# A change to a kernel

A Trainium2 kernel in raw Bass. Each change is traced through the code before it is run; then its result is given, and at the end why.

## The inputs

From the reference program:

~~~python
D_MODEL = 1024
BATCH = 1
SEQ = 256
DEPTH = 2
N_META = 16
D_MIX = D_MODEL
POOL_WIDTH = D_MIX // 4
POOL_WINDOWS = (2, 4, 8, 16)
POOL_GROUP = POOL_WIDTH // len(POOL_WINDOWS)
CONV_WIDTH = D_MIX // 4
CONV_K = 3
GLA_WIDTH = D_MIX // 2
GLA_HEADS = 4
GLA_DV = GLA_WIDTH // GLA_HEADS
GLA_DK = GLA_DV // 2
GLA_KW = GLA_HEADS * GLA_DK
GLA_GATE_RANK = 16
GLA_TAU = 16.0
GLA_CHUNK = 64
D_FF = 2816
FFN_RESID = 0.5
EPS = 1e-6
PROJ_SIZES = (POOL_WIDTH, CONV_WIDTH, CONV_WIDTH, CONV_WIDTH, GLA_KW, GLA_KW, GLA_WIDTH, GLA_GATE_RANK, GLA_WIDTH)
D_PROJ = sum(PROJ_SIZES)
kernel_name = 'hymba_pool_conv_gla_macaron_block'
_drawn_inputs = setup_inputs
def setup_inputs(seed: int = 0) -> dict:
    key = jax.random.key(seed)
    ks = jax.random.split(key, 22)
    f32 = jnp.float32
    nrm = lambda k, shape, s: jax.random.normal(k, shape, f32) * s
    gain = lambda k, shape: 1.0 + 0.02 * jax.random.normal(k, shape, f32)
    return {
        'x': nrm(ks[0], (BATCH, SEQ, D_MODEL), 1.0),
        'meta': nrm(ks[1], (N_META, D_MODEL), 1.0),
        'ffn1_pre': gain(ks[2], (DEPTH, D_MODEL)),
        'ffn1_post': gain(ks[3], (DEPTH, D_MODEL)),
        'ffn1_wg': nrm(ks[4], (DEPTH, D_MODEL, D_FF), D_MODEL ** -0.5),
        'ffn1_wu': nrm(ks[5], (DEPTH, D_MODEL, D_FF), D_MODEL ** -0.5),
        'ffn1_wd': nrm(ks[6], (DEPTH, D_FF, D_MODEL), D_FF ** -0.5),
        'mix_pre': gain(ks[7], (DEPTH, D_MODEL)),
        'mix_post': gain(ks[8], (DEPTH, D_MODEL)),
        'w_in': nrm(ks[9], (DEPTH, D_MODEL, D_PROJ), D_MODEL ** -0.5),
        'pool_w': nrm(ks[10], (DEPTH, len(POOL_WINDOWS), POOL_GROUP, POOL_GROUP), POOL_GROUP ** -0.5),
        'pool_scale': gain(ks[11], (DEPTH, POOL_WIDTH)),
        'conv_w': nrm(ks[12], (DEPTH, CONV_K, CONV_WIDTH), CONV_K ** -0.5),
        'gla_w2': nrm(ks[13], (DEPTH, GLA_GATE_RANK, GLA_KW), GLA_GATE_RANK ** -0.5),
        'gla_b2': nrm(ks[14], (DEPTH, GLA_KW), 0.01),
        'gla_norm': gain(ks[15], (DEPTH, GLA_WIDTH)),
        'w_out': nrm(ks[16], (DEPTH, D_MIX, D_MODEL), D_MIX ** -0.5),
        'ffn2_pre': gain(ks[17], (DEPTH, D_MODEL)),
        'ffn2_post': gain(ks[18], (DEPTH, D_MODEL)),
        'ffn2_wg': nrm(ks[19], (DEPTH, D_MODEL, D_FF), D_MODEL ** -0.5),
        'ffn2_wu': nrm(ks[20], (DEPTH, D_MODEL, D_FF), D_MODEL ** -0.5),
        'ffn2_wd': nrm(ks[21], (DEPTH, D_FF, D_MODEL), D_FF ** -0.5),
    }
def setup_inputs(seed=0):
    import zlib
    import numpy as np
    out = dict(_drawn_inputs(seed))
    spreads = {}
    factors = {'ffn1_post': 3.232,
     'mix_post': 2.691,
     'pool_scale': 12.181,
     'gla_b2': 8.0,
     'gla_norm': 13.593,
     'ffn2_pre': 4.072,
     'ffn2_post': 16.417}
    for name, (base, spread) in spreads.items():
        noise = np.random.default_rng([zlib.crc32(name.encode()), seed]).standard_normal(out[name].shape)
        drawn = base * np.exp(spread * noise) if base else spread * noise
        out[name] = __import__('jax').numpy.asarray(drawn.astype(out[name].dtype))
    for name, factor in factors.items():
        out[name] = (out[name] * factor).astype(out[name].dtype)
    return out
~~~

## The kernel

This version passes the check below. Parts that the changes do not touch are left out, as marked.

~~~python
from contextlib import ExitStack
import numpy as np
import concourse.bass as bass
from concourse import mybir
ALU = mybir.AluOpType
ACT = mybir.ActivationFunctionType
F32 = mybir.dt.float32
F32R = mybir.dt.float32r
I32 = mybir.dt.int32
U32 = mybir.dt.uint32
P = 128
NMETA = 16
D = 1024
KT = D // P
# ... lines 15 to 19 left out
RING = 4
# ... lines 21 to 52 left out
def trunk(nc, x, meta, ffn1_pre, ffn1_post, ffn1_wg, ffn1_wu, ffn1_wd, mix_pre, mix_post, w_in,
# ... lines 54 to 56 left out
    T = SEQ + NMETA
    DEPTH = w_in.shape[0]
    TAIL = T - 2 * P
    FFN_UNITS = 2 * GROUPS + 4 * len(DOWN_K)
    phases = []
    u0 = 0
    for layer in range(DEPTH):
        for kind in ("ffn1", "mix", "ffn2"):
            last = layer == DEPTH - 1
            phases.append(dict(
                kind=kind, layer=layer, u0=u0, b=len(phases),
                f=2 * layer + (kind == "ffn2"),
                m=layer,
                t_in=NMETA if last and kind == "ffn2" else 0,
                t_out=NMETA if last and kind != "ffn1" else 0))
            u0 += MIX_UNITS if kind == "mix" else FFN_UNITS
    NB = len(phases)
# ... lines 74 to 78 left out
    with ctx:
        def sb(name, shape, dt=F32):
            return ctx.enter_context(nc.sbuf_tensor(name, shape, dt))
        def sem(name):
            return ctx.enter_context(nc.semaphore(name))
# ... lines 84 to 87 left out
        last_gain = nc.alloc_sbuf_tensor_at("last_gain", [P, D], F32, offset=nc.sbuf_base - 4 * KT * T)
        f = sb("f", [P, KT, T])
        out_tok = nc.alloc_sbuf_tensor_at("out_tok", [P, 2, D], F32, offset=nc.sbuf_base - 4 * KT * T)
# ... lines 91 to 99 left out
        eps = sb("eps", [P, 1])
# ... lines 101 to 106 left out
        mean4 = sb("mean4", [P, T // 4])
        root4 = sb("root4", [P, T // 4])
        stats = mean4[:, 0:24].rearrange("p (t n) -> p t n", t=2)
        moments, last_ms, last_rms, last_inv = (mean4[:, 24 + 4 * i:28 + 4 * i].rearrange("p (t n) -> p t n", t=2)
# ... lines 111 to 132 left out
        x_tok = place("x_tok", [P, 2, D])
        meta_tok = place("meta_tok", [NMETA, D])
# ... lines 135 to 140 left out
        la = place("la", [P, 2, T])
# ... lines 142 to 166 left out
        ps = ctx.enter_context(nc.psum_tensor("ps", [P, 8, 512], F32))
# ... lines 168 to 182 left out
        ends_tr = sem("ends_tr")
        staged = [sem(f"staged{i}") for i in range(4)]
        par_ready = sem("par_ready")
# ... lines 186 to 190 left out
        pre_root = sem("pre_root")
        pre_inv = sem("pre_inv")
        pre_bc = sem("pre_bc")
        r_pre_out = sem("r_pre_out")
        post_root = sem("post_root")
        post_inv = sem("post_inv")
        post_bc = sem("post_bc")
        eps_set = sem("eps_set")
        dve = sem("dve")
        gate_ready = sem("gate_ready")
        silu_done = sem("silu_done")
        up_evac = sem("up_evac")
        hid_mul = sem("hid_mul")
        hid_hi_ready = sem("hid_hi_ready")
        hid_lo_ready = sem("hid_lo_ready")
        pair_out = sem("pair_out")
        sq_pair = sem("sq_pair")
        sq_used = sem("sq_used")
        ss_post = sem("ss_post")
        done_out = sem("done_out")
        last_gain_in = sem("last_gain_in")
# ... lines 212 to 217 stand in the diff
        tile_done = sem("tile_done")
        z_mm = sem("z_mm")
        z_out = sem("z_out")
        lt_step = sem("lt_step")
        dec_arg = sem("dec_arg")
        dec_exp = sem("dec_exp")
        q_dec = sem("q_dec")
        k_dec = sem("k_dec")
        job_mm = sem("job_mm")
        vt_mm = sem("vt_mm")
        act_out = sem("act_out")
        inv_exp = sem("inv_exp")
        cp_out = sem("cp_out")
        g_silu = sem("g_silu")
        pool_win = sem("pool_win")
        pool_own = sem("pool_own")
# ... lines 234 to 240 left out
        o_root = sem("o_root")
        o_inv = sem("o_inv")
# ... lines 243 to 267 left out
        def load_rows(eng, name, src, per, landed):
            r0 = C[name][0]
            if name == "conv_w":
                by_tile = src.rearrange("l j (a p) -> (l j a) p", p=P)
            else:
                by_tile = src.rearrange("l (a p) -> (l a) p", p=P)
# ... lines 274 to 278 left out
        def squares(blk, pair):
            if phases[blk]["kind"] == "mix":
                return sq_odd if pair % 2 else sq_even
            return sq_all[:, 2 * pair:2 * pair + 2]
        def spread(ph_t0, n):
            w = (T - ph_t0) // 4
            src = ps[:, 4:8, 0:w]
            return src if n == 1 else src.unsqueeze(1).to_broadcast([P, n, 4, w])
# ... lines 287 to 292 left out
        def _(sp):
            def load(slot, value, *copies):
                sp.wait_ge(unit_lo, value)
                for dst, src in copies:
                    sp.dma_start(dst, src).then_inc(raw_in[slot], 16)
            def first_unit():
                wg, wu, _ = weights(phases[0])
                dst = raw[:, 0].rearrange("p (s k n) -> p s k n", s=2, k=4)
                sp.dma_start(meta_tok[:, :], meta).then_inc(x_in[0], 16)
                for half in range(2):
                    cols, ks = slice(half * 512, half * 512 + 512), slice(2 * half, 2 * half + 2)
                    for tt in range(2):
                        sp.dma_start(x_tok[:, tt, cols], x[0, tt * P:(tt + 1) * P, cols]).then_inc(x_in[half], 16)
                    if half:
                        sp.dma_start(dst[:, 0, ks], wg[:, ks, 0:256]).then_inc(raw_in[0], 16)
                    sp.dma_start(dst[:, 1, ks], wu[:, ks, 0:256]).then_inc(raw_in[0] if half else first_in, 16)
            def other_rows():
                for name, src, per in rows[1:]:
                    load_rows(sp, name, src, per, par_in)
# ... lines 312 to 322 left out
            for ph in phases:
                u0, layer = ph["u0"], ph["layer"]
                if ph["kind"] != "mix":
                    wg, wu, wd = weights(ph)
                    def up_unit(j, value, cols):
                        slot = (u0 + j) % RING
                        dst = raw[:, slot].rearrange("p (s k n) -> p s k n", s=2, k=4)
                        ks = slice(4 * (j % 2), 4 * (j % 2) + 4)
                        load(slot, value, (dst[:, 0], wg[:, ks, cols]), (dst[:, 1], wu[:, ks, cols]))
# ... lines 332 to 342 left out
                    if ph["b"] == NB - 1:
                        for half in range(2):
                            k0, cols = 0, slice(half * 512, half * 512 + 512)
                            for j, nk in enumerate(LAST_K):
                                u = u0 + UP_UNITS + len(LAST_K) * half + j
                                dst = raw[:, u % RING, 0:nk * 512].rearrange("p (k n) -> p k n", k=nk)
                                hk = nk // 2
                                load(u % RING, u + 1, (dst[:, 0:hk], wd[:, k0:k0 + hk, cols]),
                                     (dst[:, hk:nk], wd[:, k0 + hk:k0 + nk, cols]))
                                k0 += nk
                            if half == 0:
                                sp.wait_ge(unit_used, u0 + UP_UNITS + RING)
                                sp.dma_start(last_gain[:, :], ffn2_post[layer:layer + 1, :].to_broadcast([P, D]))\
                                  .then_inc(last_gain_in, 16)
                        continue
                    with sp.Fori(0, KT // 2) as i:
                        k0 = 0
                        for j, nk in enumerate(DOWN_K):
                            slot = (u0 + UP_UNITS + j) % RING
                            dst = raw[:, slot, 0:nk * 256].rearrange("p (k n) -> p k n", k=nk)
                            cols = bass.ds(i * 256, 256)
                            load(slot, i * 4 + (u0 + UP_UNITS + j + 1),
                                 (dst[:, 0:3], wd[:, k0:k0 + 3, cols]), (dst[:, 3:nk], wd[:, k0 + 3:k0 + nk, cols]))
                            k0 += nk
                else:
                    wi = w_in[layer].rearrange("(k p) n -> p k n", p=P)
                    wo = w_out[layer].rearrange("(k p) n -> p k n", p=P)
                    def block_unit(j, w, k0, nk, c0, n):
                        slot = (u0 + j) % RING
                        dst = raw[:, slot, 0:nk * n].rearrange("p (k n) -> p k n", k=nk)
                        half = nk // 2
                        load(slot, u0 + j + 1, (dst[:, 0:half], w[:, k0:k0 + half, c0:c0 + n]),
                             (dst[:, half:nk], w[:, k0 + half:k0 + nk, c0:c0 + n]))
# ... lines 376 to 381 left out
            for n, (tt, half) in enumerate(((0, 0), (0, 1), (1, 0), (1, 1))):
                cols = slice(half * 512, half * 512 + 512)
                sp.wait_ge(staged[n], 1)
                sp.dma_start(out[0, tt * P:(tt + 1) * P, cols], out_tok[:, tt, cols]).then_inc(done_out, 16)
            sp.wait_ge(done_out, 64)
        @block.scalar
        def _(act):
            dummies = iter(range(tables.shape[1]))
            def load_table(function):
                n = next(dummies)
                act.activation(tables[:, n:n + 1], ones[:, 0:1], function)
            act.dma_start(cst[:, 0:P], consts[:, 0:P]).then_inc(ident_in, 16)
            load_rows(act, *rows[0], gain_in)
            act.dma_start(raw[:, 0, 0:512].rearrange("p (k n) -> p k n", k=2), weights(phases[0])[0][:, 0:2, 0:256])\
               .then_inc(first_in, 16)
            act.wait_ge(ones_set, 1)
            load_table(ACT.Copy)
            def high(slot, n, arrived, free):
                act.wait_ge(raw_in[slot], arrived)
                act.wait_ge(unit_used, free)
# ... lines 402 to 407 stand in the diff
                    act.activation(x_hi[:, kk, t0:T], h[:, kk, t0:T], ACT.Copy,
                                   scale=col(gain, layer, kk)).then_inc(xh_ready, 1)
                    act.activation(f[:, kk, t0:T], h[:, kk, t0:T], ACT.Square).then_inc(sq_ready, 1)
            def pair_evac(blk, pair, bank, t0, sem_, count):
                src = ps[:, bank:bank + 2, 0:T - t0]
                mix = phases[blk]["kind"] == "mix"
                if pair < 3:
                    act.wait_ge(sem_, count)
                    if pair == 2 and mix:
                        act.wait_ge(sq_used, 2 * phases[blk]["m"] + 1)
                    dst = squares(blk, pair)
                    act.activation(dst[:, :, t0:T], src, ACT.Square).then_inc(sq_pair, 1)
                    act.activation(f[:, 2 * pair:2 * pair + 2, t0:T], src, ACT.Copy).then_inc(pair_out, 1)
                else:
                    if mix:
                        act.wait_ge(sq_used, 2 * phases[blk]["m"] + 2)
                    dst = squares(blk, 3)
                    act.wait_ge(tile_done, blk + 1)
                    act.activation(dst[:, 0, t0:T], src[:, 0], ACT.Square).then_inc(sq_pair, 1)
                    act.wait_ge(sem_, count)
                    act.activation(dst[:, 1, t0:T], src[:, 1], ACT.Square).then_inc(sq_pair, 1)
            def high_x(kk):
                act.wait_ge(h_ready, kk + 1)
                act.activation(x_hi[:, kk, :], h[:, kk, :], ACT.Copy, scale=col("ffn1_pre", 0, kk)).then_inc(xh_ready, 1)
            def first_high(half):
                tiles = lambda w: w[:, 0].rearrange("p (s n) -> p s n", s=2)[:, :, 512 * half:512 * half + 512]
                if half:
                    act.wait_ge(raw_in[0], 32)
                else:
                    act.wait_ge(first_in, 32)
                act.activation(tiles(w_hi), tiles(raw), ACT.Copy).then_inc(unit_hi if half else first_hi, 1)
            first_high(0)
            act.wait_ge(par_ready, 1)
            for kk in range(4):
                high_x(kk)
            first_high(1)
            for kk in range(4, KT):
                high_x(kk)
            high_unit(1, UNIT)
# ... lines 447 to 453 stand in the diff
                    split_h(bnd, {"ffn1": "ffn1_pre", "mix": "mix_pre", "ffn2": "ffn2_pre"}[ph["kind"]], layer, t0)
                else:
# ... lines 456 to 463 stand in the diff
                if ph["kind"] != "mix":
                    fi = ph["f"]
                    def group(parity, ua, i4, i32, idx, dst, first=False):
                        high(ua % RING, UNIT, i32 + 32 * (ua // RING + 1), i4 + (ua + 1))
                        if first:
                            load_table(ACT.Silu)
                        act.wait_ge(gate_ready, idx)
                        act.activation(gate[:, parity, :, t0:T], gate[:, parity, :, t0:T], ACT.Silu)\
                           .then_inc(silu_done, 1)
                        high((ua + 1) % RING, UNIT, i32 + 32 * ((ua + 1) // RING + 1), i4 + (ua + 2))
                        act.wait_ge(hid_mul, idx)
                        act.activation(dst, up[:, parity, :, t0:T], ACT.Copy).then_inc(hid_hi_ready, 1)
                    group(0, u0 + RING, 0, 0, GROUPS * fi + 1, hid_hi[:, 0:2, t0:T], first=True)
                    with act.Fori(0, GROUPS // 2) as i:
                        for g in (1, 2):
                            group(g % 2, u0 + 2 * g + RING, i * 4, i * 32, i * 2 + (GROUPS * fi + g + 1),
                                  hid_hi[:, bass.ds(i * 4 + 2 * g, 2), t0:T])
                    d0 = u0 + UP_UNITS
# ... lines 482 to 497 stand in the diff
                                high_unit(u, DOWN_K[j] * 256)
                            elif j < 3 and bnd < NB - 1:
                                high_unit(u, UNIT)
                        pair_evac(bnd, pair, 4 + 2 * (pair % 2), t0, unit_used, last_of(ph, UP_UNITS + 4 * pair + 3))
                else:
                    m, t1 = ph["m"], ph["t_out"]
                    def ahead(j):
                        high_unit(u0 + j, UNIT)
                    def decays(j):
                        act.wait_ge(dec_arg, JOBS * m + j + 1)
                        n = T if j < TAILED or j == JOBS - 1 else 2 * P
                        if j == 0:
                            act.activation(inv_dec[:, :, :], dec[:, 0], ACT.Exp, scale=-1.0 / TAU).then_inc(inv_exp, 1)
                            act.wait_ge(inv_exp, m + 1)
                        act.activation(dec[:, j % 2, :, 0:n], dec[:, j % 2, :, 0:n], ACT.Exp, scale=1.0 / TAU)\
                           .then_inc(dec_exp, 1)
                    def scores_out(j):
                        act.wait_ge(job_mm, JOBS * m + j + 1)
                        bank = job_bank(j)
                        if j < JOBS - 2:
                            bs = 2 * BASE << (j - 1)
                            hf = bs // 2
                            for o in range(0, P, bs):
                                src = ps[o:o + hf, bank:bank + 2, 0:4 * hf].rearrange("p r (g t) -> p r g t", g=4)
                                dst = s_all[o:o + hf, :, :, o + hf:o + bs].rearrange("p c (a r) t -> p r (c a) t", r=2)
                                last = act.activation(dst, src, ACT.Copy)
                        elif j == JOBS - 2:
                            last = act.activation(
                                s_all[:, 0, :, P:2 * P].rearrange("p (a r) t -> p r a t", r=2),
                                ps[:, bank:bank + 2, 0:2 * P].rearrange("p r (a t) -> p r a t", a=2), ACT.Copy)
                        else:
                            for c, at in ((0, 2 * P), (1, P)):
                                src = ps[:, bank:bank + 2, 2 * TAIL * c:2 * TAIL * (c + 1)]
                                last = act.activation(
# ... lines 532 to 538 stand in the diff
                    act.activation(lt[:, :, :], lt[:, :, :], ACT.Exp, scale=-1.0).then_inc(lt_step, 1)
                    act.wait_ge(lt_step, 3 * m + 2)
                    act.activation(lt[:, :, :], lt[:, :, :], ACT.Ln, bias=1.0).then_inc(lt_step, 1)
                    ahead(4)
                    ahead(5)
                    act.wait_ge(unit_used, last_of(ph, 2))
                    act.activation(v[:, 0:2, :], ps[:, 6:8, 0:T], ACT.Copy).then_inc(v_out, 1)
                    decays(0)
                    decays(1)
                    ahead(6)
                    act.wait_ge(unit_used, last_of(ph, 3))
                    act.activation(v[:, 2:4, :], ps[:, 0:2, 0:T], ACT.Copy).then_inc(v_out, 1)
                    act.activation(la[:, 1, :], r_pre[:, :], ACT.Square).then_inc(r2_out, 1)
                    ahead(7)
                    decays(2)
                    act.wait_ge(vt_mm, m + 1)
# ... lines 555 to 558 left out
                    for ch in range(2):
                        act.activation(v_tok[:, ch, :], ps[:, ch, :], ACT.Copy, scale=r_tok[:, ch:ch + 1])
                    act.activation(v_tok[0:TAIL, 2, :], ps[0:TAIL, 6, :], ACT.Copy, scale=r_tok[0:TAIL, 2:3])\
# ... lines 562 to 567 left out
                    scores_out(4)
                    decays(6)
                    ahead(9)
                    act.wait_ge(cp_out, MASKED * m + MASKED)
                    for o in range(0, P, 32):
                        last = act.activation(s_all[o:o + 32, :, :, o:o + 32].rearrange("p c (a r) t -> p r (c a) t", r=2),
                                              s_c[o:o + 32], ACT.Copy)
                    last.then_inc(act_out, 1)
                    decays(7)
                    scores_out(5)
                    ahead(10)
                    def high_y(dst, src, **kw):
                        act.activation(dst, src, ACT.Copy, **kw).then_inc(y_hi, 1)
                    act.wait_ge(pool_mm, m + 1)
                    for a in range(2):
                        high_y(yq_hi[:, a, :], ps[:, 2 + a, 0:T], scale=col("pool_scale", layer, a))
# ... lines 584 to 590 stand in the diff
                    for p_ in range(2):
# ... lines 592 to 599 stand in the diff
                        act.activation(g_out[:, 2 * n:2 * n + 2, :], g_out[:, 2 * n:2 * n + 2, :], ACT.Silu)\
                           .then_inc(g_silu, 1)
                        if n == 0:
                            ahead(12)
                    for a in range(4):
                        act.wait_ge(y_ready, 6 * m + a + 3)
# ... lines 606 to 612 stand in the diff
                    ahead(16)
                    pair_evac(bnd, 2, 4, t1, half_done, m + 1)
                    pair_evac(bnd, 3, 6, t1, unit_used, last_of(ph, 13))
# ... lines 616 to 623 stand in the diff
            def mark(ins):
                ins.then_inc(dve, 1)
                own[0] += 1
                return own[0]
            def low(slot, n, count):
                v_.wait_ge(unit_hi, count)
                v_.tensor_tensor(w_lo[:, slot, 0:n], raw[:, slot, 0:n], f32(w_hi[:, slot, 0:n]), ALU.subtract)\
                  .then_inc(unit_lo, 1)
            def low_unit(u, n):
                low(u % RING, n, u + 1)
            def tok(r, a, t0):
                return r[:, t0:T].unsqueeze(1).to_broadcast([P, a, T - t0])
            def new_h(bnd, post, pre, layer, layer_pre, t0):
                def low_x(kk):
                    v_.wait_ge(xh_ready, 8 * bnd + kk + 1)
                    v_.scalar_tensor_tensor(x_lo[:, kk, t0:T], h[:, kk, t0:T], col(pre, layer_pre, kk),
                                            f32(x_hi[:, kk, t0:T]), ALU.mult, ALU.subtract).then_inc(xl_ready, 1)
                c = {}
                def scale(kk, n):
                    v_.wait_ge(pair_out, 4 * (bnd - 1) + kk // 2 + 1)
                    fq = f[:, kk, t0:T].rearrange("p (j t) -> p j t", j=4) if n == 1 else \
                        f[:, kk:kk + 2, t0:T].rearrange("p k (j t) -> p k j t", j=4)
                    c[kk] = c[kk + n - 1] = mark(v_.tensor_tensor(fq, fq, spread(t0, n), ALU.mult))
                def add(kk):
                    v_.wait_ge(dve, c[kk])
                    v_.scalar_tensor_tensor(h[:, kk, t0:T], f[:, kk, t0:T], col(post, layer, kk),
                                            h[:, kk, t0:T], ALU.mult, ALU.add).then_inc(h_ready, 1)
                v_.wait_ge(post_bc, bnd)
                for kk in range(KT):
                    if kk < 2:
                        scale(kk, 1)
                    elif kk % 2 == 0:
                        scale(kk, 2)
# ... lines 657 to 663 stand in the diff
                    w4 = T // 4
                    for j in range(4):
                        rows_ = slice(32 * j, 32 * j + NMETA)
# ... lines 667 to 676 stand in the diff
                    low_unit(d0 + j, LAST_K[j % len(LAST_K)] * 512)
                def gained(tt, half):
                    cols = slice(half * 512, half * 512 + 512)
                    return v_.scalar_tensor_tensor(out_tok[:, tt, cols], ps[:, 4 + 2 * half + tt, :], 0.5,
                                                   last_gain[:, cols], ALU.mult, ALU.mult)
                for j in range(RING, len(LAST_K) + RING):
                    low_last(j)
                v_.wait_ge(last_gain_in, 16)
                v_.wait_ge(unit_used, d0 + len(LAST_K) + RING)
                for tt in range(2):
                    v_.bn_stats(stats[:, tt, 0:6], ps[:, 4 + tt, :])
                    gained(tt, 0)
                for j in range(len(LAST_K) + RING, 2 * len(LAST_K)):
                    low_last(j)
                for tt in range(2):
                    v_.wait_ge(tok_mm, tt + 1)
                    c = mark(v_.bn_stats(stats[:, tt, 6:12], ps[:, 6 + tt, :]))
                    v_.wait_ge(dve, c)
                    c = mark(v_.bn_aggr(moments[:, tt, :], stats[:, tt, :]))
                    v_.wait_ge(dve, c)
                    v_.scalar_tensor_tensor(last_ms[:, tt, 0:1], moments[:, tt, 0:1], moments[:, tt, 0:1],
# ... lines 698 to 705 stand in the diff
                        v_.scalar_tensor_tensor(out_tok[:, tt, cols], out_tok[:, tt, cols], last_inv[:, tt, 0:1],
                                                ps[:, 2 * tt + half, :], ALU.mult, ALU.add)\
                          .then_inc(staged[2 * tt + half], 1)
            def other_parameters():
                v_.wait_ge(ends_tr, 1 + KT + 1)
                c = mark(v_.tensor_copy(par[:, n_first:n_rows], ps[:, 6, T + n_first:T + n_rows]))
                v_.wait_ge(dve, c)
                for name in ("ffn1_post", "ffn2_post"):
                    cs = slice(C[name][0], C[name][0] + DEPTH * KT)
                    last = v_.tensor_scalar(par[:, cs], par[:, cs], 0.5, None, ALU.mult)
                c = mark(last)
                v_.wait_ge(dve, c)
                v_.sem_inc(par_ready, 1)
            v_.memset(ones[:, :], 1.0).then_inc(ones_set, 1)
            v_.memset(eps[:, :], EPS).then_inc(eps_set, 1)
            for _ in range(RING):
# ... lines 722 to 731 left out
                  .then_inc(unit_lo if half else first_lo, 1)
            v_.wait_ge(ends_tr, 1)
            v_.tensor_copy(par[:, 0:n_first], ps[:, 7, T:T + n_first]).then_inc(par_ready, 1)
            def low_x(kk):
                v_.wait_ge(xh_ready, kk + 1)
                v_.scalar_tensor_tensor(x_lo[:, kk, :], h[:, kk, :], col("ffn1_pre", 0, kk),
                                        f32(x_hi[:, kk, :]), ALU.mult, ALU.subtract).then_inc(xl_ready, 1)
            for kk in range(KT):
                v_.wait_ge(ends_tr, kk + 2)
                v_.tensor_copy(h[:, kk, :], ps[:, kk, 0:T]).then_inc(h_ready, 1)
                if kk == 3:
                    first_low(0)
            first_low(1)
            for kk in range(4):
                low_x(kk)
            low_unit(1, UNIT)
# ... lines 748 to 754 stand in the diff
            for ph in phases:
                u0, layer, bnd, t0 = ph["u0"], ph["layer"], ph["b"], ph["t_in"]
                low_unit(u0 + 3, UNIT)
                if ph["kind"] != "mix":
                    fi = ph["f"]
                    def group(parity, ua, i4, idx, first=False):
                        low(ua % RING, UNIT, i4 + (ua + 1))
                        if first:
                            v_.wait_ge(r_pre_out, bnd + 1)
                        v_.wait_ge(unit_used, i4 + (ua + 2))
                        v_.wait_ge(hid_lo_ready, idx)
                        bank = 4 * parity
                        v_.tensor_tensor(gate[:, parity, :, t0:T], ps[:, bank:bank + 2, 0:T - t0],
                                         tok(r_pre, 2, t0), ALU.mult).then_inc(gate_ready, 1)
                        v_.tensor_tensor(up[:, parity, :, t0:T], ps[:, bank + 2:bank + 4, 0:T - t0],
# ... lines 770 to 793 left out
                    t_end = t0
                else:
                    m, t_end = ph["m"], ph["t_out"]
# ... lines 797 to 800 left out
                    def exponents(j):
# ... lines 802 to 805 left out
                        if j == 0:
                            bb = by_block(b, BASE, T)
                            c = mark(v_.tensor_tensor(mid[:, :, :], bb[:, :, :, 0], bb[:, :, :, BASE - 1], ALU.add))
# ... lines 809 to 841 left out
                    def take_scores(j):
                        v_.wait_ge(job_mm, JOBS * m + j + 1)
                        bank = job_bank(j)
                        src = ps[:, bank:bank + 2, 0:P].rearrange("p r (g t) -> p r g t", g=4)
                        if j:
                            v_.wait_ge(cp_out, MASKED * m + j)
                        last = v_.copy_predicated(
                            s_c[:, :, :, :], mask(j, P, 32).unsqueeze(1).unsqueeze(1).to_broadcast([P, 2, 4, 32]), src)
# ... lines 850 to 855 left out
                    def low_y(n, kk, src):
                        v_.wait_ge(y_hi, 8 * m + n)
                        hi, lo = (yq_hi, yq_lo) if kk < 4 else (x_hi, x_lo)
                        v_.tensor_tensor(lo[:, kk, :], src, f32(hi[:, kk, :]), ALU.subtract).then_inc(y_lo, 1)
                    def out_of_psum(name, dst, bank, used, by=r_pre):
                        v_.wait_ge(unit_used, last_of(ph, used))
                        v_.tensor_tensor(dst, ps[:, bank:bank + 2, 0:T], tok(by, 2, 0), ALU.mult).then_inc(m_evac, 1)
                    v_.wait_ge(z_mm, m + 1)
                    for a in range(2):
                        last = v_.tensor_scalar(la[:, a, :], ps[:, 4 + a, 0:T], col("gla_b2", layer, a),
# ... lines 866 to 873 left out
                    c = mark(v_.scalar_tensor_tensor(flat(la), flat(la), 0.0, flat(lt), ALU.min, ALU.subtract))
                    v_.wait_ge(dve, c)
                    for a in range(2):
                        c = mark(v_.tensor_tensor_scan(b[:, a, :], ones[:, 0:T], la[:, a, :], 0.0, ALU.mult, ALU.add))
# ... lines 878 to 907 left out
                    out_of_psum("cc", c_cu[:, :, :], 2, 6, by=la[:, 1, :])
# ... lines 909 to 916 left out
                    v_.tensor_tensor(z_pad[:, :, 2:2 + T], ps[:, 0:2, 0:T], c_cu[:, :, :], ALU.mult).then_inc(m_evac, 1)
                    v_.wait_ge(m_evac, EVACS * m + OUT["cu"])
                    for a in range(2):
                        c = mark(v_.tensor_scalar(c_cu[:, a, :], z_pad[:, a, 2:2 + T], col("conv_w", layer, 4 + a),
                                                  None, ALU.mult))
                    for j in (1, 0):
                        for a in range(2):
                            v_.wait_ge(dve, c - 1)
                            c = mark(v_.scalar_tensor_tensor(c_cu[:, a, :], z_pad[:, a, j:j + T],
                                                             col("conv_w", layer, 2 * j + a), c_cu[:, a, :],
                                                             ALU.mult, ALU.add))
                    for a in range(2):
                        v_.wait_ge(dve, c - 1 + a)
                        v_.tensor_tensor(c_cu[:, a, :], c_cu[:, a, :], c_b[:, a, :], ALU.mult).then_inc(y_ready, 1)
                    ahead(10)
                    for a in range(2):
# ... lines 933 to 940 stand in the diff
                                                       g_out[:, a, :], ALU.mult, ALU.mult)
                    gated(0)
                    gated(1)
                    out_of_psum("g1", g_out[:, 2:4, :], 0, 9)
                    gated(2)
                    gated(3).then_inc(og_done, 1)
                    v_.wait_ge(og_done, m + 1)
                    v_.wait_ge(o_bc, m + 1)
                    for a in range(4):
                        v_.tensor_tensor(y_head[:, a, :], y_head[:, a, :], ps[:, 4 + a, 0:T], ALU.mult).then_inc(y_ready, 1)
                        if a > 0:
                            low_y(a + 4, 3 + a, y_head[:, a - 1, :])
                    low_y(8, 7, y_head[:, 3, :])
                    for j in range(12, 17):
                        ahead(j)
                for n in range(2):
# ... lines 957 to 963 stand in the diff
        def _(pool):
            pool.memset(wp[:, :, :, :], 0.0).then_inc(zeroed, 1)
            pool.sem_inc(hid_lo_ready, 1)
            pool.sem_inc(hid_lo_ready, 1)
            for ph in phases:
                bnd, t0 = ph["b"], ph["t_in"]
                if ph["kind"] != "mix":
                    fi = ph["f"]
                    def group(parity, idx, dst_hi, dst_lo):
                        pool.wait_ge(silu_done, idx)
                        pool.wait_ge(up_evac, idx + 2)
                        pool.tensor_tensor(up[:, parity, :, t0:T], gate[:, parity, :, t0:T],
                                           up[:, parity, :, t0:T], ALU.mult).then_inc(hid_mul, 1)
                        pool.wait_ge(hid_hi_ready, idx)
                        pool.tensor_tensor(dst_lo, up[:, parity, :, t0:T], f32(dst_hi), ALU.subtract)\
                            .then_inc(hid_lo_ready, 1)
# ... lines 980 to 1041 left out
        def _(pe):
# ... lines 1043 to 1046 left out
            def unit(slot, count, view, k_list, m_list, bank, xs, t0, k_first, k_last, high=None, low=None,
                     m_sets=None, after=None, before_last=None, at=-1, between=None):
                pe.wait_ge(unit_lo, count)
# ... lines 1050 to 1089 left out
            def add_tile(bank, src, t0, first, last):
                w4 = (T - t0) // 4
                for j in range(4):
                    ins = pe.matmul(ps[32 * j:32 * j + 32, bank, 0:w4], ones[:, 0:32],
                                    src[:, t0 + j * w4:t0 + (j + 1) * w4], start=first, stop=last)
                return ins
            def spread_roots(t0, done):
                w4 = (T - t0) // 4
                for j in range(4):
                    ins = pe.matmul(ps[:, 4 + j, 0:w4], ones[32 * j:32 * j + 1, 0:P], root4[32 * j:32 * j + 1, 0:w4],
                                    start=True, stop=True)
                ins.then_inc(done, 1)
            def sum_pair(blk, t0, pair):
                pe.wait_ge(sq_pair, 5 * blk + pair + 1)
                mix = phases[blk]["kind"] == "mix"
                if pair == 0 and mix:
                    pe.wait_ge(pair_out, 4 * blk + 2)
                for n in range(2):
                    last = add_tile(3, squares(blk, pair)[:, n], t0, pair == 0 and n == 0, False)
                if pair < 2 and mix:
                    last.then_inc(sq_used, 1)
            def sum_tile(blk, t0, n):
                pe.wait_ge(sq_pair, 5 * blk + 4 + n)
                last = add_tile(3, squares(blk, 3)[:, n], t0, False, n == 1)
                if n == 1:
                    last.then_inc(ss_post, 1)
            def opening(ph, view_of, t0):
# ... lines 1117 to 1122 stand in the diff
                def decay_gate():
                    pe.wait_ge(r_pre_out, bnd + 1)
                    pe.wait_ge(mix_in, 48)
                    for a in range(2):
                        last = pe.matmul(ps[:, 4 + a, 0:T], w2[:, ph["layer"], a * P:(a + 1) * P], glow, start=True,
                                         stop=True)
                    last.then_inc(z_mm, 1)
                def with_low(j):
                    view = view_of((u0 + j) % RING)
                    for kk in range(4):
                        kg = 4 * j + kk
                        if ph["kind"] == "mix" and kg == 2:
                            spread_pre()
                        if ph["kind"] == "mix" and kg == 5:
                            decay_gate()
                        pe.wait_ge(xl_ready, 8 * bnd + kg + 1)
# ... lines 1139 to 1169 left out
                if ph["kind"] == "mix":
                    pe.wait_ge(glow_ready, 1)
                    w4 = T // 4
                    for kk in range(KT):
                        for j in range(4):
                            last = pe.matmul(ps[32 * j:32 * j + NMETA, 5, 0:w4], w_glow[:, ph["layer"] * KT + kk, :],
                                             h[:, kk, j * w4:(j + 1) * w4], start=kk == 0, stop=kk == KT - 1)
# ... lines 1177 to 1185 left out
            def last_down(d0, hid_tile, ups):
                def products(half, j, tt):
                    u = d0 + len(LAST_K) * half + j
                    nk, k0 = LAST_K[j], sum(LAST_K[:j])
                    o = ps[:, 4 + 2 * half + tt, :]
                    rows_ = slice(NMETA + tt * P, NMETA + (tt + 1) * P)
                    w = lambda w_, kk: w_[:, u % RING, kk * 512:(kk + 1) * 512]
                    pe.wait_ge(unit_lo, u + 1 + RING)
                    for kk in range(nk):
                        kg = k0 + kk
                        if half == 0 and tt == 0:
# ... lines 1197 to 1201 left out
                def residual(tt, half):
                    for kk in range(4 * half, 4 * half + 4):
                        last = pe.transpose(ps[:, 2 * tt + half, (kk % 4) * P:(kk % 4 + 1) * P],
                                            h[:, kk, NMETA + tt * P:NMETA + (tt + 1) * P], ident)
                    last.then_inc(ends_tr, 1)
                n = len(LAST_K)
                for half in range(2):
                    for j in range(n if half == 0 else n - 2):
                        products(half, j, 0)
                        products(half, j, 1).then_inc(unit_used, 1)
                        if (half, j) == (0, 3):
                            pe.wait_ge(up_evac, ups)
                            for tt, hf in ((0, 0), (0, 1), (1, 0)):
                                residual(tt, hf)
                for tt in range(2):
                    for j in (n - 2, n - 1):
                        last = products(1, j, tt)
# ... lines 1219 to 1231 left out
            for kk in range(KT):
# ... lines 1233 to 1236 left out
                if kk == KT - 1:
                    pe.wait_ge(par_ready, 1)
                pe.transpose(ps[:, kk, 0:NMETA], meta_tok[:, kk * P:(kk + 1) * P], ident[0:NMETA, 0:NMETA])
                for tt in range(2):
                    last = pe.transpose(ps[:, kk, NMETA + tt * P:NMETA + (tt + 1) * P],
                                        x_tok[:, tt, kk * P:(kk + 1) * P], ident)
                last.then_inc(ends_tr, 1)
            pe.wait_ge(h_ready, 4)
            for ph in phases:
                u0, layer, bnd, t0 = ph["u0"], ph["layer"], ph["b"], ph["t_in"]
                xs = (x_hi, x_lo)
                if ph["kind"] != "mix":
# ... lines 1249 to 1258 left out
                    if bnd == 0:
                        pe.wait_ge(par_ready, 2)
# ... lines 1261 to 1290 left out
                    t_end = t0
                else:
                    m, t1 = ph["m"], ph["t_out"]
                    t_end = t1
# ... lines 1295 to 1413 left out
                    def spread_o():
                        pe.wait_ge(o_inv, m + 1)
                        pe.wait_ge(og_done, m + 1)
                        for hh in range(HEADS):
                            last = pe.matmul(ps[:, 4 + hh, 0:T], ones[32 * hh:32 * hh + 1, 0:P],
                                             la[32 * hh:32 * hh + 1, 1, :], start=True, stop=True)
                        last.then_inc(o_bc, 1)
                    pe.wait_ge(o_root, m + 1)
# ... lines 1422 to 1430 left out
                pe.wait_ge(post_root, bnd + 1)
                stay_warm(3, 1)
                pe.wait_ge(post_inv, bnd + 1)
                pe.wait_ge(pair_out, 4 * bnd + 4)
                spread_roots(t_end, post_bc)
# ... lines 1436 to 1451 left out
~~~

## The check

Each version is built for the chip and then run in the instruction-level simulator with its race detector on. The run must end, and the outputs must be finite and agree with the reference within bounds. A version can fail by a data race, a semaphore race, a deadlock, NaN or inf, wrong values, a read of memory that it has not written, or a refusal by the build. The simulator fills memory that was never written with NaN and refuses most reads of bytes that still belong to an earlier tile. The race detector takes semaphore waits and drains, with what follows from them, as order. Queue order serves between TensorE's matmuls and transposes, except in the row-tile case below; on another engine it does not order a compute instruction's write after an earlier compute instruction's read, whatever the distance. It also counts as data races, when nothing orders them, two engines on one PSUM bank and 32-partition quadrant, reads included; two matmuls from different row tiles of one tiling mode into one bank and quadrant; and two Pool instructions in which different Q7 cores both read or both write the same 16 partitions, the cores being counted from each operand's start partition. A wait on an engine's compute instruction covers its earlier compute instructions. Most reads of SBUF or PSUM bytes last written under another tensor's name are refused, padding included.

## Change 1, to the kernel above

~~~diff
--- before.py
+++ after.py
@@ -212,6 +212,7 @@
         tok_mm = sem("tok_mm")
         tok_ms = sem("tok_ms")
         tok_rms = sem("tok_rms")
+        tok_log = sem("tok_log")
         m_evac = sem("m_evac")
         m_cleared = sem("m_cleared")
         half_done = sem("half_done")
@@ -402,6 +403,10 @@
                 act.activation(w_hi[:, slot, 0:n], raw[:, slot, 0:n], ACT.Copy).then_inc(unit_hi, 1)
             def high_unit(u, n):
                 high(u % RING, n, 32 * (u // RING + 1), u + 1)
+            def inverse_root(dst, src, done_log, log_count, done, t):
+                act.activation(t, src[0], ACT.Ln, bias=eps[:, :], scale=src[1]).then_inc(done_log, 1)
+                act.wait_ge(done_log, log_count)
+                act.activation(dst, t, ACT.Exp, scale=-0.5).then_inc(done, 1)
             def split_h(bnd, gain, layer, t0):
                 for kk in range(KT):
                     act.wait_ge(h_ready, 8 * bnd + kk + 1)
@@ -447,7 +452,7 @@
             for kk in range(KT):
                 act.activation(f[:, kk, :], h[:, kk, :], ACT.Square).then_inc(sq_ready, 1)
             act.wait_ge(eps_set, 1)
-            load_table(ACT.Sqrt)
+            act.preload_act_table_set("natural_log_exp_and_others")
             for ph in phases:
                 u0, layer, bnd, t0 = ph["u0"], ph["layer"], ph["b"], ph["t_in"]
                 if bnd:
@@ -456,8 +461,7 @@
                     high_unit(u0 + 2, UNIT)
                 w4 = (T - t0) // 4
                 act.wait_ge(ss_pre, bnd + 1)
-                act.activation(mean4[:, 0:w4], ps[:, 4, 0:w4], ACT.Sqrt, bias=eps[:, :],
-                               scale=1.0 / D).then_inc(pre_root, 1)
+                inverse_root(root4[:, 0:w4], (ps[:, 4, 0:w4], 1.0 / D), pre_root, bnd + 1, pre_inv, mean4[:, 0:w4])
                 high_unit(u0 + 3, UNIT)
                 act.wait_ge(pre_bc, bnd + 1)
                 act.activation(quarters(r_pre, t0), spread(t0, 1), ACT.Copy).then_inc(r_pre_out, 1)
@@ -482,16 +486,16 @@
                     if bnd == NB - 1:
                         for j in range(RING, 2 * len(LAST_K)):
                             high_unit(d0 + j, LAST_K[j % len(LAST_K)] * 512)
-                        load_table(ACT.Sqrt)
+                        act.preload_act_table_set("natural_log_exp_and_others")
                         for tt in range(2):
                             act.wait_ge(tok_ms, tt + 1)
-                            act.activation(last_rms[:, tt, 0:1], last_ms[:, tt, 0:1], ACT.Sqrt, bias=eps[:, :])\
-                               .then_inc(tok_rms, 1)
+                            inverse_root(last_inv[:, tt, 0:1], (last_ms[:, tt, 0:1], 1.0), tok_log, tt + 1, tok_rms,
+                                         last_rms[:, tt, 0:1])
                         continue
                     for pair in range(KT // 2):
                         last_pair = pair == KT // 2 - 1
                         if last_pair:
-                            load_table(ACT.Sqrt)
+                            act.preload_act_table_set("natural_log_exp_and_others")
                         for j in range(4):
                             u = d0 + 4 * pair + j + RING
                             if not last_pair:
@@ -532,7 +536,6 @@
                                     s_all[:, c, :, at:at + TAIL].rearrange("p (a r) t -> p r a t", r=2),
                                     src.rearrange("p r (a t) -> p r a t", a=2), ACT.Copy)
                         last.then_inc(act_out, 1)
-                    act.preload_act_table_set("natural_log_exp_and_others")
                     act.wait_ge(z_out, m + 1)
                     act.activation(lt[:, :, :], la[:, :, :], ACT.Abs).then_inc(lt_step, 1)
                     act.wait_ge(lt_step, 3 * m + 1)
@@ -584,7 +587,6 @@
                     scores_out(6)
                     ahead(11)
                     scores_out(7)
-                    load_table(ACT.Sqrt)
                     for a in range(2):
                         act.wait_ge(y_ready, 6 * m + a + 1)
                         high_y(yq_hi[:, 2 + a, :], c_cu[:, a, :])
@@ -592,8 +594,7 @@
                         act.wait_ge(o_mm, 2 * m + p_ + 1)
                         act.activation(o_sq2[:, p_], ps[:, 4 + 2 * p_:6 + 2 * p_, 0:T], ACT.Square).then_inc(o_sq, 1)
                     act.wait_ge(o_sum, m + 1)
-                    act.activation(la[:, 0, :], ps[:, 3, 0:T], ACT.Sqrt, bias=eps[:, :], scale=1.0 / P)\
-                       .then_inc(o_root, 1)
+                    inverse_root(la[:, 1, :], (ps[:, 3, 0:T], 1.0 / P), o_root, m + 1, o_inv, la[:, 0, :])
                     load_table(ACT.Silu)
                     for n in range(2):
                         act.wait_ge(m_evac, EVACS * m + OUT[("g0", "g1")[n]])
@@ -606,7 +607,7 @@
                         high_y(x_hi[:, 4 + a, :], y_head[:, a, :])
                     ahead(13)
                     ahead(14)
-                    load_table(ACT.Sqrt)
+                    act.preload_act_table_set("natural_log_exp_and_others")
                     ahead(15)
                     for pair in range(2):
                         pair_evac(bnd, pair, 2 * pair, t1, unit_used, last_of(ph, 11))
@@ -616,8 +617,7 @@
                 t_end = ph["t_out"] if ph["kind"] == "mix" else t0
                 act.wait_ge(ss_post, bnd + 1)
                 w4 = (T - t_end) // 4
-                act.activation(mean4[:, 0:w4], ps[:, 3, 0:w4], ACT.Sqrt, bias=eps[:, :],
-                               scale=1.0 / D).then_inc(post_root, 1)
+                inverse_root(root4[:, 0:w4], (ps[:, 3, 0:w4], 1.0 / D), post_root, bnd + 1, post_inv, mean4[:, 0:w4])
         @block.vector
         def _(v_):
             own = [0]
@@ -657,7 +657,6 @@
                     add(kk)
                 for kk in range(KT):
                     low_x(kk)
-                invert(pre_root, bnd + 1, pre_inv, phases[bnd]["t_in"])
                 if phases[bnd]["kind"] == "mix":
                     v_.wait_ge(pre_inv, bnd + 1)
                     v_.wait_ge(glow_mm, phases[bnd]["m"] + 1)
@@ -667,10 +666,6 @@
                         last = v_.tensor_tensor(glow[:, j * w4:(j + 1) * w4], ps[rows_, 5, 0:w4], root4[rows_, 0:w4],
                                                 ALU.mult)
                     last.then_inc(glow_out, 1)
-            def invert(root, count, done, t0):
-                w4 = (T - t0) // 4
-                v_.wait_ge(root, count)
-                v_.reciprocal(root4[:, 0:w4], mean4[:, 0:w4]).then_inc(done, 1)
             def last_rows(u0):
                 d0 = u0 + UP_UNITS
                 def low_last(j):
@@ -698,8 +693,6 @@
                                             moments[:, tt, 1:2], ALU.mult, ALU.add).then_inc(tok_ms, 1)
                     gained(tt, 1)
                     v_.wait_ge(tok_rms, tt + 1)
-                    c = mark(v_.reciprocal(last_inv[:, tt, 0:1], last_rms[:, tt, 0:1]))
-                    v_.wait_ge(dve, c)
                     for half in range(2):
                         cols = slice(half * 512, half * 512 + 512)
                         v_.wait_ge(ends_tr, 2 + KT + 2 * tt + half + 1)
@@ -748,7 +741,6 @@
             for kk in range(4, KT):
                 low_x(kk)
             other_parameters()
-            invert(pre_root, 1, pre_inv, 0)
             low_unit(2, UNIT)
             POST = {"ffn1": "ffn1_post", "mix": "mix_post", "ffn2": "ffn2_post"}
             PRE = {"ffn1": "ffn1_pre", "mix": "mix_pre", "ffn2": "ffn2_pre"}
@@ -933,8 +925,6 @@
                         low_y(a + 3, 2 + a, c_cu[:, a, :])
                     out_of_psum("g0", g_out[:, 0:2, :], 2, 8)
                     ahead(11)
-                    v_.wait_ge(o_root, m + 1)
-                    v_.reciprocal(la[:, 1, :], la[:, 0, :]).then_inc(o_inv, 1)
                     def gated(a):
                         v_.wait_ge(g_silu, 2 * m + a // 2 + 1)
                         return v_.scalar_tensor_tensor(y_head[:, a, :], ps[:, 4 + a, 0:T], col("gla_norm", layer, a),
@@ -957,7 +947,6 @@
                     v_.wait_ge(sq_pair, 5 * bnd + 4 + n)
                     last = v_.tensor_copy(f[:, 6 + n, t_end:T], ps[:, 6 + n, 0:T - t_end])
                 last.then_inc(pair_out, 1)
-                invert(post_root, bnd + 1, post_inv, t_end)
                 nx = phases[bnd + 1]
                 new_h(bnd + 1, POST[ph["kind"]], PRE[nx["kind"]], layer, nx["layer"], t_end)
         @block.gpsimd
@@ -1117,6 +1106,8 @@
                 u0, bnd = ph["u0"], ph["b"]
                 def spread_pre():
                     pe.wait_ge(pre_inv, bnd + 1)
+                    if bnd == 0:
+                        pe.wait_ge(par_ready, 2)
                     if ph["kind"] == "mix":
                         pe.wait_ge(glow_out, ph["m"] + 1)
                     spread_roots(t0, pre_bc)
~~~

### Trace

1. The hunks in order.
- A semaphore `tok_log` is added.
- `inverse_root` on ScalarE: Ln into `t`, wait on its count, Exp with scale -0.5 into `dst`.
- The Sqrt table load before the phases becomes the log/exp preload.
- Pre norm: reads bank 4, writes `mean4` then `root4`, raises `pre_root` then `pre_inv`.
- Last phase: `last_rms` and `last_inv`, semaphores `tok_log` and `tok_rms`. The preload also replaces Sqrt in the down loop.
- Mix: the early preload and one Sqrt load go. `inverse_root` writes `la[:, 0, :]` then `la[:, 1, :]`. A preload follows the Silu work.
- Post norm: reads bank 3, writes `mean4` then `root4`, raises `post_root` then `post_inv`.
- VectorE loses `invert` and its three calls, the `o_root` wait with its reciprocal, and in `last_rows` the marked reciprocal with its `v_.wait_ge(dve, c)`.
- `spread_pre` on TensorE gains `par_ready >= 2` for phase 0.

2. Arithmetic and legality. Exp(-0.5·Ln(s·x+eps)) equals 1/sqrt(s·x+eps). For the token path the scale is 1.0 and eps is the bias, as before. ScalarE may read PSUM banks 3 and 4 and write SBUF. The arguments are mean squares plus 1e-6, so Ln stays finite. The Trainium skill's ScalarE page puts exp and ln together in `natural_log_exp_and_others` and budgets exp at hundreds of ULP, about 1e-5 relative, halved in effect by nothing harmful here. No value problem is visible.

3. Does Exp read Ln's result in order? `act.wait_ge(done_log, log_count)` stands between them. The counts are bnd+1 for pre and post, m+1 for `o_root`, and tt+1 (1, then 2) for `tok_log`. Each semaphore gets one increment per use, and ScalarE is its only raiser. No cycle arises, because each wait is on the instruction just before it.

4. `mean4` reuse: Ln writes it while an earlier Exp may still read it, and queue order does not cover that. After the pre Exp, `pre_inv` goes to TensorE, `spread_roots(t0, pre_bc)` follows, and ScalarE itself waits `pre_bc >= bnd+1`; the post Ln comes later. After the post Exp, `post_inv` leads to `post_bc`, then VectorE's `h_ready`, then `split_h`'s `act.wait_ge(h_ready, ...)`, and only then the next pre Ln. Closed in both directions.

5. `root4` is now written by ScalarE. Its readers are TensorE's `spread_roots` and VectorE's glow multiply. For phase 1 (mix) VectorE waits `pre_inv >= 2`, reads, and raises `glow_out`; `spread_pre` waits `glow_out >= 1`. The post write waits `ss_post`, raised by a later TensorE instruction. The following pre write waits `h_ready`, which rests on `post_bc`. Every overwrite follows the earlier reads.

6. What did `pre_inv` carry through VectorE in phase 0? `other_parameters()` reads `ps[:, 6, T + n_first:...]`, and `spread_pre` writes banks 4 to 7. The new `pe.wait_ge(par_ready, 2)` takes over: the first increment is the copy from bank 7, the second is `v_.sem_inc(par_ready, 1)` after a `dve` wait. The VectorE copies into `h` from banks 0 to 7 precede it and are covered. For later phases, `scale` reads banks 4 to 7, but `h_ready` is raised by adds behind `c[kk]` waits, and the squares wait for it before `ss_pre` can fire. Closed.

7. What did `post_inv` carry? The VectorE copies of `ps[:, 6 + n]` into `f`. TensorE still has `pe.wait_ge(pair_out, 4 * bnd + 4)` before `spread_roots`, and the fourth increment is that copy's. Closed.

8. `la[:, 1, :]` is overwritten by ScalarE's Exp. VectorE reads it in `out_of_psum("cc", ..., by=la[:, 1, :])`. ScalarE has already waited `y_ready >= 6m+2`, raised by VectorE after that read. The readers of the result wait `o_inv`, and banks 4 to 7 are guarded by `og_done`, which comes after `gated(3)`. VectorE's next write to `la`, in the next layer, follows `o_bc`. Bank 3 between g0's evacuation and the sums lies in omitted TensorE lines, but the removed reciprocal did not order TensorE's sums, since it came after `o_root`. Closed as far as the change reaches.

9. Token path, `last_inv`. For tt = 0, VectorE raises `tok_ms` to 1. ScalarE runs Ln into `last_rms[:, 0, 0:1]` and Exp into `last_inv[:, 0, 0:1]`, raising `tok_rms` to 1, and VectorE waits on it. The scalar is ordered. For tt = 1 the bytes are different ones. VectorE's `stats` in `mean4` also follow the last pre Exp, through `pre_bc` and `r_pre_out`.

10. The removed wait in that loop may have guarded more than the reciprocal. VectorE's new sequence for tt = 0 is:
 - the `scalar_tensor_tensor` into `last_ms`, `.then_inc(tok_ms, 1)`;
 - `gained(tt, 1)`, which writes `out_tok[:, 0, 512:1024]` and raises nothing;
 - `v_.wait_ge(tok_rms, 1)`;
 - half 0: `ends_tr` wait, then read and write `out_tok[:, 0, 0:512]`, raising `staged[0]`;
 - half 1: `ends_tr` wait, then read and write `out_tok[:, 0, 512:1024]`, raising `staged[1]`.
Formerly the marked reciprocal came after `gained(tt, 1)`, and a wait on it covered that earlier write.

11. Does `tok_rms` order `gained(0, 1)`? Its chain begins at `tok_ms`, attached to the instruction before `gained(0, 1)`. It therefore covers `gained(0, 0)` and `gained(1, 0)`, both issued earlier, but not `gained(0, 1)`.

12. Could the `ends_tr` wait order it? That count is raised by TensorE transposes. For TensorE to know `gained(0, 1)` finished, VectorE would have to raise something at or after it. The first increment after it is `staged[0]` at half 0, which is waited on by SP for the output DMA; VectorE never waits on anything following from it. The first `dve` mark after it, for tt = 1, comes after both halves of tt = 0. Omitted TensorE lines cannot supply an increment that VectorE does not make.

13. For tt = 1 the same gap recurs: `gained(1, 1)` writes `out_tok[:, 1, 512:1024]`, and half 1 reads it. Only the half-0 instruction and waits on other events lie between. The Trainium skill's VectorE page says DRAIN does not make a same-engine read-after-write safe and that a semaphore is wanted. It also records that one intervening VectorE operation removed the stale read in its measurement, so silicon might give right values here. The detector, however, takes waits and drains as order, and neither covers this pair. The surrounding code also waits at distance one: the conv taps use `v_.wait_ge(dve, c - 1)` with one operation between producer and reader.

14. Weighing. Table preloads, bank use, semaphore counts, `root4`, `mean4` and `la` all hold. One fault is left and it is on every schedule: write then read and rewrite of `out_tok[:, tt, 512:1024]` on VectorE, unordered since the reciprocal's `dve` wait went. No deadlock, NaN or value fault is met ahead of it. The forecast is a data race in `last_rows`, with a small doubt over whether the intervening half-0 instruction is accepted as order.

Verdict before the run: it fails with a data race (chance of passing: 8 in 100).

### Result

The version failed with a data race.

~~~text
RaceCondition: Single-core race (core 0)
READ(out_tok_51) without proper synchronization with prior op WRITE(out_tok_51) which is DVE instruction #555, but this READ is only synchronized with DVE instructions through #554.
Prior Instruction I-2612 : DVE TensorScalarPtr out=[dt.float32@out_tok_51_set+512:[[2048, 128], [1, 512]]] in=[dt.float32@ps_set+3072:[[4096, 128], [1, 512]], 0.5, dt.float32@last_gain_50_set+512:[[1024, 128], [1, 512]]] op0=AluOpType.mult reverse0=False op1=AluOpType.mult reverse1=False apply_transpose=False is_tensor_scalar_addr=False is_scalar_tensor_tensor=True is_tensor_tensor_scan=False negate_second_output=False 
Current Instruction I-2617 : DVE TensorScalarPtr wait:S[ends_tr]>=12 out=[dt.float32@out_tok_51_set+512:[[2048, 128], [1, 512]]] in=[dt.float32@out_tok_51_set+512:[[2048, 128], [1, 512]], dt.float32@mean4_set+36:[[68, 128], [1, 1]], dt.float32@ps_set+512:[[4096, 128], [1, 512]]] op0=AluOpType.mult reverse0=False op1=AluOpType.add reverse1=False apply_transpose=False is_tensor_scalar_addr=False is_scalar_tensor_tensor=True is_tensor_tensor_scan=False negate_second_output=False  update:S[staged1]++1
~~~

## Trying a fix

Steps 10 and 11 found this. I-2612 is `gained(0, 1)`, DVE #555; I-2617 is the half-1 instruction raising `staged1`, synchronized only through #554, the `tok_ms` producer. Step 13's tt = 1 pair needs the same repair: a completion count on `gained(tt, 1)`, waited on before the halves.

~~~diff
--- before.py
+++ after.py
@@ -692,6 +692,7 @@
                     v_.scalar_tensor_tensor(last_ms[:, tt, 0:1], moments[:, tt, 0:1], moments[:, tt, 0:1],
                                             moments[:, tt, 1:2], ALU.mult, ALU.add).then_inc(tok_ms, 1)
-                    gained(tt, 1)
+                    c = mark(gained(tt, 1))
                     v_.wait_ge(tok_rms, tt + 1)
+                    v_.wait_ge(dve, c)
                     for half in range(2):
                         cols = slice(half * 512, half * 512 + 512)
~~~

The wait on `dve` now covers the write of `gained(tt, 1)` and all earlier VectorE instructions, for both token tiles. `gained` returns its instruction, which carries no other increment, and the new mark takes the place of the removed reciprocal's, so later counts stay as they were. No cycle can form. What remains is the risk that the race hid a later fault or that the Ln and Exp tables leave too large an error against the bounds. Chance of passing: 88 in 100.

The patched version passed the check.

The pass confirms that the race is gone for both token tiles and that the Ln and Exp results stay within the bounds; the patched version was not run on a chip. The patch cures the fault and keeps the whole change. Half 0 does not touch the columns of `gained(tt, 1)`, so the wait could stand in the loop before half 1 alone.

## Why change 1 failed

The deciding rule is the check's own: waits and drains make order, and the one VectorE instruction between this write and this read did not. Before the change, the wait on the marked reciprocal protected these columns. The Trainium skill's VectorE page agrees that DRAIN does not make a same-engine read-after-write safe, but it measured one intervening operation as removing the stale read. Harm on a chip is thus unclear: this pair was not run there.

The trace in hindsight. The forecast was right, and by the real cause; steps 10 and 11 decided it. Step 12 holds: in the printed code only SP waits on `staged[0]`, and the tt = 1 `bn_stats` mark comes only after both tt = 0 halves. The result settles step 14's doubt: the intervening half-0 instruction does not count as order. The patched version's pass supports the closings in steps 3 to 9 for the check. Step 8 rested in part on omitted TensorE lines and said so.

To carry over. When an instruction with its mark and wait is removed or moves to another engine, list the earlier reads and writes on the old engine that the wait also covered. For each one whose bytes a later instruction touches in conflict, check that some wait or explicit drain still orders the two, such as a wait through a semaphore chain that starts at the earlier access or at a later compute instruction of its engine.
